# A change to a kernel

A Trainium2 kernel in raw Bass. Each change is traced through the code before it is run; then its result is given, and at the end why.

## The inputs

From the reference program:

~~~python
D_MODEL = 1024
BATCH = 1
SEQ = 256
DEPTH = 1
DEC_BATCH = 8
DEC_SEQ = 4
PAST_LEN = 1024
PAGE_SIZE = 128
MIX_W = D_MODEL
POOL_W = MIX_W // 2
POOL_WINDOWS = (2, 4, 8, 16)
N_POOL_GROUPS = 4
POOL_GW = POOL_W // N_POOL_GROUPS
POOL_STATE = 15
ATT_W = MIX_W - POOL_W
HEAD_DIM = 128
N_HEADS = ATT_W // HEAD_DIM
IDX_HEADS = 8
IDX_DIM = 64
TOPK_MAX = 256
ROPE_THETA = 10000.0
Q_BLOCK = 128
N_KEYS = 128
N_EXPERTS = N_KEYS * N_KEYS
PEER_HEADS = 8
PEER_TOPK = 16
PEER_QDIM = 256
PEER_HALF = PEER_QDIM // 2
PEER_BLOCK = 128
EPS = 1e-6
SPLIT_SIZES = (POOL_W, N_HEADS * HEAD_DIM, HEAD_DIM, HEAD_DIM, IDX_HEADS * IDX_DIM, IDX_DIM, IDX_HEADS)
IN_W = POOL_W + N_HEADS * HEAD_DIM + 2 * HEAD_DIM + IDX_HEADS * IDX_DIM + IDX_DIM + IDX_HEADS
kernel_name = "hybrid_pool_dsa_peer_step"
_drawn_inputs = setup_inputs
def setup_inputs(seed: int = 0) -> dict:
    key = jax.random.key(seed)
    ks = jax.random.split(key, 24)
    f32 = jnp.float32
    n_pages = PAST_LEN // PAGE_SIZE
    n_used = DEC_BATCH * n_pages
    n_pool = (n_used * 5 + 3) // 4
    nrm = lambda k, shape, s: jax.random.normal(k, shape, f32) * s
    perm = jax.random.permutation(ks[0], n_pool)[:n_used]
    return {
        "x_prompt": nrm(ks[1], (BATCH, SEQ, D_MODEL), 1.0),
        "x_sample": nrm(ks[2], (DEC_BATCH, DEC_SEQ, D_MODEL), 1.0),
        "cache_k": nrm(ks[3], (DEPTH, n_pool, PAGE_SIZE, HEAD_DIM), 1.0),
        "cache_v": nrm(ks[4], (DEPTH, n_pool, PAGE_SIZE, HEAD_DIM), 1.0),
        "cache_ik": nrm(ks[5], (DEPTH, n_pool, PAGE_SIZE, IDX_DIM), 1.0),
        "state_pool": nrm(ks[6], (DEPTH, DEC_BATCH, POOL_STATE, POOL_W), 1.0),
        "page_table": perm.reshape(DEC_BATCH, n_pages).astype(jnp.int32),
        "norm1_g": 1.0 + nrm(ks[7], (DEPTH, D_MODEL), 0.02),
        "w_in": nrm(ks[8], (DEPTH, D_MODEL, IN_W), D_MODEL ** -0.5),
        "q_norm_g": 1.0 + nrm(ks[9], (DEPTH, HEAD_DIM), 0.02),
        "k_norm_g": 1.0 + nrm(ks[10], (DEPTH, HEAD_DIM), 0.02),
        "w_pool": nrm(ks[11], (DEPTH, N_POOL_GROUPS, POOL_GW, POOL_GW), POOL_GW ** -0.5),
        "pool_scale": 1.0 + nrm(ks[12], (DEPTH, POOL_W), 0.1),
        "w_o": nrm(ks[13], (DEPTH, MIX_W, D_MODEL), MIX_W ** -0.5),
        "norm2_g": 1.0 + nrm(ks[14], (DEPTH, D_MODEL), 0.02),
        "w_pq": nrm(ks[15], (DEPTH, D_MODEL, PEER_HEADS * PEER_QDIM), D_MODEL ** -0.5),
        "sub_keys": nrm(ks[16], (DEPTH, PEER_HEADS, 2, N_KEYS, PEER_HALF), PEER_HALF ** -0.5),
        "expert_u": nrm(ks[17], (DEPTH, N_EXPERTS, D_MODEL), D_MODEL ** -0.5),
        "expert_v": nrm(ks[18], (DEPTH, N_EXPERTS, D_MODEL), 0.35),
    }
def setup_inputs(seed=0):
    import zlib
    import numpy as np
    out = dict(_drawn_inputs(seed))
    spreads = {}
    factors = {'q_norm_g': 5.968, 'norm2_g': 2.8}
    for name, (base, spread) in spreads.items():
        noise = np.random.default_rng([zlib.crc32(name.encode()), seed]).standard_normal(out[name].shape)
        drawn = base * np.exp(spread * noise) if base else spread * noise
        out[name] = __import__('jax').numpy.asarray(drawn.astype(out[name].dtype))
    for name, factor in factors.items():
        out[name] = (out[name] * factor).astype(out[name].dtype)
    return out
~~~

## The kernel

This version passes the check below. Parts that the changes do not touch are left out, as marked.

~~~python
from contextlib import ExitStack
import numpy as np
import concourse.bass as bass
from concourse import mybir
ALU = mybir.AluOpType
ACT = mybir.ActivationFunctionType
AX = mybir.AxisListType.X
F32 = mybir.dt.float32
F32R = mybir.dt.float32r
BF16 = mybir.dt.bfloat16
I32 = mybir.dt.int32
U32 = mybir.dt.uint32
P = 128
BANK = 512
# ... lines 15 to 19 left out
def shape_constants(SEQ, DB, DS, PAST, NH, HD, IH, ID, NST):
    NT = SEQ + DB * DS
# ... lines 22 to 48 left out
    fold = np.zeros((DB * DS, DB // 4, P), np.float32)
    own = np.zeros((P, DB // 4, DB), np.float32)
    for g in range(DB // 4):
        for j in range(4):
            for h in range(IH):
                for s in range(DS):
                    row = 32 * j + h * DS + s
                    fold[(4 * g + j) * DS + s, g, row] = 1.0
                    own[row, g, 4 * g + j] = 1.0
    iota = np.tile(np.arange(P, dtype=np.float32)[None], (P, 1))
    return dict(c_rope=rope, c_band=band, c_band_state=band_state, c_band_new=band_new, c_causal=causal,
                c_causal_new=causal_new, c_fold=fold, c_own=own, c_ident=np.eye(P, dtype=np.float32), c_iota=iota)
class Named(dict):
    def __init__(self, nc, ctx):
        self.nc, self.ctx = nc, ctx
    def __missing__(self, name):
        self[name] = self.ctx.enter_context(self.nc.semaphore(name))
        return self[name]
# ... lines 67 to 73 stand in the diff
    DS = k_sample.shape[2]
    D = x_t.shape[0] * x_t.shape[1]
    HD, PAGE = cache_kt.shape[2:]
    ID = cache_ikt.shape[2]
# ... lines 78 to 81 left out
    NH = (D - PW) // HD
    NK = keys_t.shape[2]
# ... lines 84 to 88 left out
    KC = D // P
    NS = DB * DS
    NT = SEQ + NS
# ... lines 92 to 106 left out
    psum = ctx.enter_context(nc.psum_tensor("psum", [P, 8, BANK], F32))
    base = (nc.sbuf_base + 63) // 64 * 64
    WORDS = (nc.sbuf_usable_end // 4) - base // 4 - 8
    high = [0]
    def at(name, off, shape, dt=F32):
        n = int(np.prod(shape[1:])) * (2 if dt == BF16 else 4)
        assert off * 4 + n <= WORDS * 4, (name, off, n, WORDS)
        high[0] = max(high[0], off * 4 + n)
        return nc.alloc_sbuf_tensor_at(name, shape, dt, offset=base + off * 4)
    cur = [0]
# ... lines 117 to 121 left out
    ident = take("ident", [P, P])
    iota16 = take("iota16", [P, P], BF16)
    gains = take("gains", [P, 2 * KC + NG])
    NU = NK
# ... lines 126 to 130 left out
    F0 = cur[0]
# ... lines 132 to 139 left out
    cur[0] = W0
# ... lines 141 to 143 left out
    band_state = take("band_state", [DB * NST, NG, NS])
    band_new = take("band_new", [NS, NG, NS])
# ... lines 146 to 153 left out
    diag0 = take("diag0", [P, IH, P])
    assert cur[0] <= W0 + DB * NPG * HD <= W0 + 3 * KC * ZQ
    cur[0] = W0 + DB * NPG * HD
    SLICES = 4
# ... lines 158 to 163 stand in the diff
    prob_p = take("prob_p", [P, NH, SEQ])
    sr_s = at("sr_s", cur[0], [P, 4, NK])
    probT = take("probT", [P, NPG, P])
# ... lines 167 to 169 left out
    cur[0] = Z0
# ... lines 171 to 173 left out
    iqT = at("iqT", A1, [P, IH // 2, SEQ])
    ikT_p = at("ikT_p", A1 + IH // 2 * SEQ, [P, SEQ])
    sq2 = at("sq2", A1, [P, KC, NT])
    h2 = take("h2", [P, KC, NT])
    xT = take("xT", [P, KC, NT])
    D0 = cur[0]
    dT = take("dT", [P, NG, NT])
    assert cur[0] <= F0 + NK * NT
    cur[0] = F0 + NK * NT
# ... lines 183 to 193 left out
    cur[0] = F0 + NK * NT + 8 * D
# ... lines 195 to 206 left out
    cur[0] = F0 + NK * NT + 10 * D
# ... lines 208 to 214 left out
    cur[0] = F0 + NK * NT + 10 * D + 2 * KC * NT
# ... lines 216 to 222 left out
    cur[0] = T0
# ... lines 224 to 228 left out
    cur[0] = Z0 + 2 * RSLOTS * NK
# ... lines 230 to 233 left out
    cur[0] = D0
# ... lines 235 to 237 left out
    assert cur[0] <= F0 + NK * NT
    cur[0] = F0
    RING = 4
    store = take("store", [P, NU, NT])
    w_raw = at("w_raw", cur[0], [P, RING, KC, P])
# ... lines 243 to 254 stand in the diff
    top_ps = psum[:, 0, 3 * P:3 * P + 3 * RH].rearrange("p (t h) -> p t h", t=3)
    sum_ps = psum[:, 0, 3 * P + 3 * RH:3 * P + 6 * RH].rearrange("p (t h) -> p t h", t=3)
# ... lines 257 to 263 stand in the diff
    def bc(ap, axis, n):
        a = ap.unsqueeze(axis)
# ... lines 266 to 272 stand in the diff
    K_POOL = DB * NPG - K_SP
    UNITS = ((0, 2), (0, 3), (0, 1), (1, 2), (1, 3), (1, 1), (0, 0), (1, 0))
    CHUNKS = (0, 2, 4, 6, 1, 3, 5, 7)
# ... lines 276 to 280 left out
    G_STEPS = NT // NB
    G_END = G_AT + G_STEPS
    LAST = 2 * NU
    assert G_AT % RING == 0 and G_END % RING == 0 and G_END <= NU - RING
    v_rows = expert_v.rearrange("a (n p) d -> (a n) p d", p=P)
    gain_loads = [(pages[0:1, :], page_table.rearrange("b n -> (b n)").unsqueeze(0)), (gains[:, :], gain_cols)]
    early_loads = [
        (rope[0:NS, 2, :], c_rope[SEQ:NT, :]), (rope[:, 0:2, :], c_rope[0:SEQ, :].rearrange("(t p) c -> p t c", p=P)),
# ... lines 289 to 298 left out
    def page_loads(eng, first, cache, dst, width, sem, pages_n):
        with eng.Fori(0, pages_n // 4) as i:
            pg = [eng.value_load(pages[0:1, bass.ds(4 * i + (first + u), 1)], min_val=0, max_val=NPOOL - 1)
                  for u in range(4)]
            for u in range(4):
                eng.dma_start(dst[:, bass.ds((4 * i + (first + u)) * width, width)],
                              cache[0, bass.ds(pg[u], 1), :, :].rearrange("a p d -> (a p) d")).then_inc(sem, 16)
    def ik_loads(eng, first, n, sem="ik_in"):
        page_loads(eng, first, cache_ikt, ikT[:].rearrange("p b k -> p (b k)"), PAGE, S[sem], n)
# ... lines 308 to 314 left out
    with nc.Block() as block:
        @block.sync
        def _(sp):
            for k in range(0, KC, 2):
                sp.dma_start(xT[:, k:k + 2, :], x_t[:, k:k + 2, :]).then_inc(S[f"x_in{k // 2}"], 16)
            sp.dma_start(ident[:], c_ident).then_inc(S["ident_in"], 16)
# ... lines 321 to 326 left out
            sp.dma_start(pool_sample[0, :, 0:NST - DS, :], state_pool[0, :, DS:NST, :]).then_inc(S["out_done"], 16)
# ... lines 328 to 371 left out
            sp.dma_start(pool_prompt[0, 0], z[P - NST:P, 1, 0:PW]).then_inc(S["rows_out"], 16)
# ... lines 373 to 384 left out
            def load_u(row, slot):
                sp.dma_start(w_raw[:, slot], expert_ut[bass.ds(row, 1)].rearrange("a p c j -> p (a c) j")
                             ).then_inc(w_in_ring[slot], 16)
            def load_v(row, slot):
                sp.dma_start(w_raw[:, slot].rearrange("p c j -> p (c j)"),
                             v_rows[bass.ds(row, 1)].rearrange("a p d -> (a p) d")).then_inc(w_in_ring[slot], 16)
# ... lines 391 to 395 left out
            for n in range(FRONT):
                sp.wait_ge(S["prod_done"], n + 1)
                load_u(n + RING, n % RING)
                if n % 3 == 1 and n < 9:
# ... lines 400 to 407 stand in the diff
                    load_u(RING * m + s, s)
            with sp.Fori(0, NU // RING) as m:
                for s in range(RING):
# ... lines 411 to 420 stand in the diff
                n = in_.shape[0]
                return pe.transpose(out, in_, ident[0:n, 0:n])
            pe.wait_ge(S["ones_set"], 1)
# ... lines 424 to 433 left out
            def z_prompt(i, first=0, last=KC):
                if i >= 4 and first == 0:
                    pe.wait_ge(S["zp_copied"], i - 3)
                for k in range(first, last):
# ... lines 438 to 440 left out
            for k in range(KC):
                pe.wait_ge(S["hT_ready"], k + 1)
                pe.wait_ge(S[f"w_in_in{k}"], 32)
                for j in range(4):
                    mm = pe.matmul(psum[32 * j:32 * j + 32, 0, 0:ZQ], hT[:, k, SEQ:NT],
                                   w_cols(j, k), start=(k == 0), stop=(k == KC - 1),
                                   tile_position=(0, 32 * j), skip_group_check=True)
# ... lines 448 to 453 left out
            def scores_s(g, q, keys, new, banks):
                for lo, w, bank in ((0, BANK, banks[0]), (BANK, BANK, banks[1]), (PAST, DS, banks[2])):
                    for j in range(4):
                        k = new(4 * g + j) if lo == PAST else keys(4 * g + j)[:, lo:lo + w]
                        mm = pe.matmul(psum[32 * j:32 * j + 32, bank, 0:w],
                                       q[:, 4 * g + j].rearrange("p h s -> p (h s)"), k, start=True, stop=True,
                                       skip_group_check=True, tile_position=(0, 32 * j))
# ... lines 461 to 472 left out
            tr(psum[:, 3, c0 + NH * n:c0 + (NH + 1) * n], z[0:n, 2, O_K:O_K + HD]).then_inc(S["heads_s_psum"], 1)
# ... lines 474 to 512 left out
            def prompt_idx(t):
# ... lines 514 to 516 left out
                for h in range(IH // 2):
                    for half in range(2):
                        rows = slice(ID * half, ID * (half + 1))
# ... lines 520 to 552 left out
            for g in range(NG):
# ... lines 554 to 557 left out
                pe.matmul(psum[:, bank, 0:REACH], z[:, 0, cols], band0[:, g, :], start=True, stop=False,
                          skip_group_check=True)
                pe.matmul(psum[:, bank, P:SEQ], z[:, 1, cols], band1[:, g, :], start=False, stop=True,
                          skip_group_check=True)
# ... lines 562 to 582 left out
            def wo_first(q):
                slice_in(q)
                for a in range(2):
                    c = CHUNKS[2 * q + a]
                    for k in range(4):
                        mm = pe.matmul(wo_bank(c), w_slice[:, q].rearrange("p (a k) j -> p a k j", a=2)[:, a, k, :],
                                       catT[:, k, 0:SEQ], start=(k == 0 and c % 2 == 0), stop=False,
                                       skip_group_check=True)
# ... lines 591 to 659 left out
            def sample_probs(g):
                pe.wait_ge(S["pnew_ready"], g + 1)
# ... lines 662 to 665 left out
                tr(psum[0:NS, 6 + g, P:2 * P], pnew[:, g, :]).then_inc(S["sT_psum"], 1)
            def sample_values(g):
                pe.wait_ge(S["v_in"], 16 * DB * NPG)
                pe.wait_ge(S["sT_copied"], g + 1)
                for n in range(-1, NPG):
                    for j in range(4):
                        rows = slice(32 * j, 32 * j + 32)
                        a, b = ((pnewT[:, g, rows], z[0:NS, 2, O_V:O_V + HD]) if n < 0 else
                                ((probT_s, probT)[g][:, n, rows], v_cache[:, 4 * g + j, n, :]))
                        mm = pe.matmul(psum[rows, 6 + g, 0:HD], a, b, start=(n < 0), stop=(n == NPG - 1),
                                       tile_position=(0, 32 * j), skip_group_check=True)
                mm.then_inc(S["ys_psum"], 1)
            def sample_heads():
                for g in range(2):
                    pe.wait_ge(S["ys_rows_copied"], g + 1)
                    tr(psum[:, 2 + g, 0:P], ys_rows[:, g, :]).then_inc(S["ysT_psum"], 1)
            def sample_wo():
                pe.wait_ge(S["w_o_in"], 16 * KC)
                pe.wait_ge(S["ys_copied"], 2)
                for k in range(KC):
                    for j in range(4):
                        mm = pe.matmul(psum[32 * j:32 * j + 32, 6, 0:2 * P], catT[:, k, SEQ:NT],
                                       w_o_sb[:, 4 * (k // 4) + j, :, k % 4, :], start=(k == 0), stop=(k == KC - 1),
                                       tile_position=(0, 32 * j), skip_group_check=True)
# ... lines 690 to 730 left out
            def rq_s(i):
# ... lines 732 to 735 left out
                for k in range(KC):
                    for j in range(4):
                        mm = pe.matmul(psum[32 * j:32 * j + 32, 6, 0:P], h2[:, k, SEQ:NT], w_slice[:, j, k, :],
                                       start=(k == 0), stop=(k == KC - 1), tile_position=(0, 32 * j),
                                       skip_group_check=True)
                mm.then_inc(S["rq_s_psum"], 1)
            def rq_s_t(i):
# ... lines 743 to 745 left out
                tr(psum[:, 7, 0:P], q_rows[:, i % 2, :]).then_inc(S["q_tr_psum"], 1)
            def rs_s(i):
                pe.wait_ge(S["q_tr_copied"], i + 1)
                for j in range(4):
                    mm = pe.matmul(psum[32 * i:32 * i + 32, 0, j * NK:(j + 1) * NK],
                                   q_tr[:, i % 2, 32 * j:32 * j + 32], keysT[:, 4 * i + j, :], start=True, stop=True,
                                   skip_group_check=True, tile_position=(0, 32 * i))
                mm.then_inc(S["rs_s_psum"], 1)
            def prod_u(s, n, free=True):
                pe.wait_ge(S["w_hi_ready"], n + 1)
                pe.wait_ge(S["w_lo_ready"], n + 1)
                if free:
                    pe.wait_ge(S["act_free"], n - 3)
                i = 0
                for c in range(KC):
                    for a, b in ((w_hi, h_hi), (w_hi, h_lo), (w_lo, h_hi)):
# ... lines 762 to 764 left out
                mm.then_inc(S["prod_done"], 1)
            def spread(s, k, free=True):
                pe.wait_ge(S["hot_ready"], k + 1)
                if free:
                    pe.wait_ge(S["g_done"], k - 1)
                for b in range(NB):
# ... lines 771 to 776 stand in the diff
                if n == 2:
                    pe.wait_ge(S["rs_copied"], 4)
                prod_u(n % RING, n, n >= RING)
                if n < 12 and n % 3 == 1:
                    rq_s(n // 3)
                if n < 12 and n % 3 == 2:
# ... lines 783 to 791 stand in the diff
                for a in range(3):
                    mm = tr(psum[0:m, SLOT_BANKS[t], a * P:(a + 1) * P],
                            slots[:, t, a].rearrange("p h k -> p (h k)")[:, 0:m])
                mm.then_inc(S["slots_psum"], 1)
            with pe.Fori(SLOTS_AT // RING, G_AT // RING) as m:
# ... lines 797 to 802 left out
            with pe.Fori(G_AT // RING + 1, G_END // RING) as m:
                for s in range(RING):
                    prod_u(s, RING * m + s)
                    spread(s, RING * m + (s - G_AT))
            with pe.Fori(G_END // RING, NU // RING) as m:
                for s in range(RING):
# ... lines 809 to 826 stand in the diff
                    mm.then_inc(S["prod_done"], 1)
            for s in range(RING):
                prod_v(s, s, first=(s == 0))
            with pe.Fori(1, NU // RING - 1) as m:
                for s in range(RING):
                    prod_v(s, RING * m + s)
            for s in range(RING):
                prod_v(s, NU - RING + s, last=(s == RING - 1))
        @block.scalar
        def _(act):
            def copy(out, in_):
                return act.activation(out, in_, ACT.Copy)
            for c in range(KC):
                act.wait_ge(S[f"x_in{c // 2}"], 16)
                act.activation(sq[:, c, :], xT[:, c, :], ACT.Square).then_inc(S["sq_ready"], 1)
# ... lines 842 to 849 left out
            def copy_z(i):
                t, j = UNITS[i]
                act.wait_ge(S["zp_done"], i + 1)
                copy(z[:, t, ZQ * j:ZQ * (j + 1)], psum[:, 4 + (i + 1) % 4, 0:ZQ]).then_inc(S["zp_copied"], 1)
# ... lines 854 to 857 left out
            def copy_heads(t):
# ... lines 859 to 864 left out
                copy(qkT[:, 0:NH, cols], psum[:, 0, :].rearrange("p (h t) -> p h t", h=NH)).then_inc(S["heads_copied"], 1)
# ... lines 866 to 880 left out
            copy(w_fold[:].rearrange("p a b -> p (a b)"), psum[:, 2, 0:2 * NS]).then_inc(S["w_fold_copied"], 1)
# ... lines 882 to 887 left out
            copy(score_s[:, PAST:KEYS], psum[0:NS, 2, 0:DS]).then_inc(S["score_s_copied"], 1)
# ... lines 889 to 892 left out
            def idx_relu(t):
                act.wait_ge(S["idx_psum"], t + 1)
                out = (rel_p0, rel_p1)[t][:].rearrange("p h k -> p (h k)")
                rows = (psum[:, 5:7, :], psum[:, 0:4, :])[t].rearrange("p a b -> p (a b)")
                act.activation(out, rows, ACT.Relu).then_inc(S["idx_relu"], 1)
# ... lines 898 to 901 left out
            for g in range(NG):
                act.wait_ge(S["pool_d_psum"], g + 1)
                copy(dT[:, g, :], psum[:, 4 + (g + 1) % 4, 0:NT]).then_inc(S["pool_d_copied"], 1)
# ... lines 905 to 936 left out
            for i, c in enumerate(CHUNKS):
                act.wait_ge(S["x1_prompt"], i + 1)
                act.activation(sq2[:, c, 0:SEQ], xT[:, c, 0:SEQ], ACT.Square).then_inc(S["sq2_ready"], 1)
            act.wait_ge(S["rstd2_half"], 1)
            act.activation(rstd_a[:, 0:SEQ], rstd_b[:, 0:SEQ], ACT.Sqrt).then_inc(S["rstd2_root"], 1)
            def copy_log(g):
# ... lines 943 to 945 left out
                copy(log_s[:, g, PAST:KEYS], psum[:, few, 0:DS]).then_inc(S["log_s_copied"], 1)
            def split_w(s, q, n, free=True):
                act.wait_ge(w_in_ring[s], 16 * q)
                if free:
                    act.wait_ge(S["prod_done"], n - 3)
                copy(w_hi[:, s], w_raw[:, s]).then_inc(S["w_hi_ready"], 1)
            def copy_q(r):
# ... lines 953 to 955 left out
                copy(q_ring[:, r % 2, :], psum[:, r % 2, 0:SEQ]).then_inc(S["rq_copied"], 1)
# ... lines 957 to 960 left out
            def copy_sT(g):
# ... lines 962 to 964 left out
                copy(pnewT[:, g, :], psum[0:NS, 6 + g, P:2 * P]).then_inc(S["sT_copied"], 1)
# ... lines 966 to 970 left out
            copy(h_hi[:, :, 0:SEQ], h2[:, :, 0:SEQ]).then_inc(S["h_hi_p"], 1)
# ... lines 972 to 988 left out
            for g in range(2):
                act.wait_ge(S["ys_psum"], g + 1)
                copy(ys_rows[:, g, :], psum[:, 6 + g, 0:HD]).then_inc(S["ys_rows_copied"], 1)
# ... lines 992 to 999 left out
            copy(wo_rows[:].rearrange("p a b -> p (a b)"), psum[:, 6, 0:2 * P]).then_inc(S["wo_rows_copied"], 1)
            act.wait_ge(S["x1_ready"], 1)
            act.activation(sq2[:, :, SEQ:NT], xT[:, :, SEQ:NT], ACT.Square).then_inc(S["sq2_s_ready"], 1)
# ... lines 1003 to 1007 left out
            copy(h_hi[:, :, SEQ:NT], h2[:, :, SEQ:NT]).then_inc(S["h_hi_s"], 1)
# ... lines 1009 to 1014 left out
            def ahead(m, s, free=True):
                n = RING * m + s
                act.wait_ge(S["prod_done"], n + 1)
                act.activation(store[:, bass.ds(n, 1)].rearrange("p a t -> p (a t)"), psum[:, 2 + s, 0:NT], ACT.Gelu
                               ).then_inc(S["act_free"], 1)
                next_w(s, m, n, free)
            def gated(m, s, done=NT):
                n = RING * m + s
                act.wait_ge(S["prod_done"], n + 1)
                a = act.activation(psum[:, 2 + s, 0:done], psum[:, 2 + s, 0:done], ACT.Gelu)
                if done < NT:
                    a = act.activation(store[:, n, done:NT], psum[:, 2 + s, done:NT], ACT.Gelu)
                a.then_inc(S["act_ready"], 1)
                next_w(s, m, n)
            for n in range(FRONT):
                ahead(n // RING, n % RING, n > 0)
                if n < 12 and n % 3 == 1:
# ... lines 1032 to 1035 left out
                    copy(q_rows[:, i % 2, :], psum[:, 6, 0:P]).then_inc(S["rq_s_copied"], 1)
                if n < 12 and n % 3 == 2:
                    i = n // 3
                    act.wait_ge(S["q_tr_psum"], i + 1)
# ... lines 1040 to 1045 stand in the diff
            with act.Fori(FRONT // RING, EXP_AT // RING) as m:
                for s in range(RING):
                    ahead(m, s)
            act.wait_ge(S["rexp_in"], 3)
# ... lines 1050 to 1054 left out
            with act.Fori(EXP_AT // RING, SLOTS_AT // RING) as m:
                for s in range(RING):
                    ahead(m, s)
            for t in range(3):
                act.wait_ge(S["slots_psum"], t + 1)
                if t < 2:
                    for i, dst in enumerate((iT, jT, wT)):
                        a = copy(dst[:, t * P:(t + 1) * P], psum[:, SLOT_BANKS[t], i * P:(i + 1) * P])
                else:
                    for j in range(4):
                        for i, dst in enumerate((iT, jT, wT)):
                            a = copy(dst[32 * j:32 * j + 32, SEQ:NT],
                                     psum[0:32, SLOT_BANKS[t], i * P + 32 * j:i * P + 32 * j + 32])
                a.then_inc(S["slots_copied"], 1)
            with act.Fori(SLOTS_AT // RING, G_AT // RING) as m:
                for s in range(RING):
                    ahead(m, s)
            for k in range(G_STEPS):
                gated((G_AT + k) // RING, k % RING, weighed(k))
            with act.Fori(G_END // RING, NU // RING - 1) as m:
                for s in range(RING):
                    gated(m, s)
# ... lines 1077 to 1083 stand in the diff
                if s >= 2:
                    act.wait_ge(S["g_done"], G_STEPS)
                    high_ag(s - 2, s - 2, False)
            act.wait_ge(S["act_free"], NU)
            for s in range(RING):
                high_ag((s + 2) % RING, s + 2, s >= 2)
                next_w(s, NU // RING, NU + s)
            with act.Fori(1, NU // RING - 1) as m:
                for s in range(RING):
                    high_ag((s + 2) % RING, RING * m + (s + 2))
                    next_w(s, m + NU // RING, RING * m + (NU + s))
            m = NU // RING - 1
            for s in range(RING):
                if s < 2:
                    high_ag((s + 2) % RING, RING * m + s + 2)
                if s < 1:
                    next_w(s, m + NU // RING, RING * m + NU + s)
        @block.gpsimd
        def _(pool):
# ... lines 1103 to 1115 left out
            for i, t in enumerate(ORDER):
# ... lines 1117 to 1135 left out
                if i == 0:
                    pool.wait_ge(S["idx_rope_done"], 1)
                    for g in range(2):
                        pool.tensor_tensor(fold_iw[:, g, :].rearrange("t (j h s) -> t j h s", j=4, s=DS),
                                           fold[:, g, :].rearrange("t (j h s) -> t j h s", j=4, s=DS),
                                           iw[0:NS, 2, :].unsqueeze(1).unsqueeze(3).to_broadcast([NS, 4, IH, DS]),
                                           ALU.mult).then_inc(S["fold_iw_ready"], 1)
            def k_loads(first, n):
                page_loads(pool, first, cache_kt, kT[:].rearrange("p b k -> p (b k)"), PAGE, S["k_in_pool"], n)
# ... lines 1145 to 1147 left out
            pool.tensor_tensor(diag0[:], bc(ident[:], 1, IH), bc(iw[:, 0, :], 2, P), ALU.mult
                               ).then_inc(S["diag_ready"], 1)
            pool.tensor_tensor(diag1[:], bc(ident[:], 1, IH), bc(iw[:, 1, :], 2, P), ALU.mult
# ... lines 1151 to 1153 left out
            def v_loads(first, n):
                page_loads(pool, first, cache_v, v_cache[:].rearrange("p b n d -> p (b n d)"), HD, S["v_in"], n)
            pool.wait_ge(S["pool_y_psum"], NG)
            v_loads(0, V_FIRST)
# ... lines 1158 to 1163 stand in the diff
                pool.wait_ge(S["w_hi_ready"], n + 1)
                pool.tensor_tensor(w_lo[:, s], w_raw[:, s], w_hi[:, s].bitcast(F32), ALU.subtract
                                   ).then_inc(S["w_lo_ready"], 1)
            low_w(0, 0)
            pool.wait_ge(S["h_hi_s"], 1)
            pool.tensor_tensor(h_lo[:, :, SEQ:NT], h2[:, :, SEQ:NT], h_hi[:, :, SEQ:NT].bitcast(F32), ALU.subtract
                               ).then_inc(S["h_lo_s"], 1)
# ... lines 1171 to 1179 stand in the diff
            def settle(ins):
                steps[0] += 1
                ins.then_inc(S["dve_step"], 1)
                dve.wait_ge(S["dve_step"], steps[0])
            def inverse_mean(out, in_, n, half):
                settle(dve.tensor_scalar(out, in_, 1.0 / n, EPS, ALU.mult, ALU.add))
                dve.reciprocal(out, out).then_inc(half, 1)
            dve.wait_ge(S["ssq_done"], 1)
            inverse_mean(rstd_b[:, :], psum[:, 4, 0:NT], D, S["rstd_half"])
# ... lines 1189 to 1192 left out
            for c in range(KC):
                dve.scalar_tensor_tensor(hT[:, c, :], xT[:, c, :], gains[:, c:c + 1], rstd_a[:, :], ALU.mult,
                                         ALU.mult).then_inc(S["hT_ready"], 1)
            def rope_qk(i):
# ... lines 1197 to 1218 left out
                dve.tensor_tensor(x[:, :, 1], tmp[2], tmp[3], ALU.add).then_inc(S["rope_done"], 1)
# ... lines 1220 to 1231 left out
            def max_p(t):
                dve.wait_ge(S["log_p_psum"], t + 1)
                rows = (psum[:, 2, :].rearrange("p (h k) -> p h k", h=NH) if t == 0 else
# ... lines 1235 to 1260 left out
            def add_wo(i):
                c = CHUNKS[i]
                dve.wait_ge(S["wo_psum"], i + 1)
                dve.tensor_tensor(xT[:, c, 0:SEQ], xT[:, c, 0:SEQ], psum[:, 4 + c // 2, (c % 2) * SEQ:(c % 2 + 1) * SEQ],
                                  ALU.add).then_inc(S["x1_prompt"], 1)
# ... lines 1266 to 1286 left out
            dve.scalar_tensor_tensor(bias_s[:, PAST:KEYS], work_s[:, PAST:KEYS], NEG, causal_new[:, :], ALU.mult,
                                     ALU.add).then_inc(S["bias_s_ready"], 1)
# ... lines 1289 to 1297 left out
            for g in range(2):
# ... lines 1299 to 1301 left out
                dve.tensor_tensor(pnew[:, g, :].rearrange("p (b s) -> p b s", b=DB), bc(own[:, g, :], 2, DS),
                                  bc(log_s[:, g, PAST:KEYS], 1, DB), ALU.mult).then_inc(S["pnew_ready"], 1)
# ... lines 1304 to 1388 left out
            def hots(k):
                token = slice(NB * k, NB * (k + 1))
# ... lines 1391 to 1394 left out
                dve.tensor_tensor(eq_ps, bc(iota_ps, 1, NB), bc(iT[:, token], 2, NU), ALU.is_equal
# ... lines 1396 to 1398 left out
                dve.tensor_tensor(i_hot[:, k % 2], eq_ps, bc(wT[:, token], 2, NU), ALU.mult
                                  ).then_inc(S["hot_ready"], 1)
            def gate(s, n, steps, done=NT):
                dve.wait_ge(S["act_ready"], n - (G_AT - 1))
                dve.wait_ge(S["g_done"], steps)
                row = store[:, bass.ds(n, 1)].rearrange("p a t -> p (a t)")[:, 0:done]
                dve.tensor_tensor(row, psum[:, 2 + s, 0:done], row, ALU.mult).then_inc(S["act_free"], 1)
            def weigh(k):
                n = G_AT + k
# ... lines 1408 to 1414 stand in the diff
                dve.tensor_tensor(part[:, 0:n], g[:, 0:n], part[:, 0:n], ALU.mult).then_inc(S["g_done"], 1)
            hots(0)
            for k in range(G_STEPS):
                n = G_AT + k
                if k + 1 < G_STEPS:
# ... lines 1420 to 1423 left out
            gate(RING - 1, G_END - 1, G_STEPS)
            with dve.Fori(G_END // RING, NU // RING - 1) as m:
                for s in range(RING):
                    gate(s, RING * m + s, G_STEPS)
            def low_ag(s, v, free=True):
# ... lines 1429 to 1437 stand in the diff
                    low_ag(s - 2, s - 2, False)
            for s in range(2, RING):
                low_ag(s, s)
# ... lines 1441 to 1451 stand in the diff
    import concourse.bacc as bacc
    from concourse.bass_utils import run_bass_kernel_spmd
    nc = bacc.Bacc("TRN2", target_bir_lowering=False, num_devices=1)
    a = {n: np.ascontiguousarray(inputs[n]) for n in _INS}
    SEQ, D = inputs["x_prompt"].shape[1:]
    DB, DS, _ = inputs["x_sample"].shape
    _, _, PAGE, HD = inputs["cache_k"].shape
    ID = inputs["cache_ik"].shape[3]
    NST, PW = a["state_pool"].shape[2:]
    NH = (D - PW) // HD
    IH = (inputs["w_in"].shape[2] - PW - NH * HD - 2 * HD - ID) // (ID + 1)
    PAST = a["page_table"].shape[1] * PAGE
    KC = D // P
    def cols(w):
        return np.ascontiguousarray(w.reshape(KC, P, -1, P).transpose(2, 1, 0, 3))
    def per_part(g):
        return g.reshape(-1, P).T
    x = np.concatenate([inputs["x_prompt"].reshape(SEQ, D), inputs["x_sample"].reshape(DB * DS, D)])
    a["x_t"] = np.ascontiguousarray(x.reshape(SEQ + DB * DS, KC, P).transpose(2, 1, 0))
    a["cache_kt"] = np.ascontiguousarray(inputs["cache_k"].transpose(0, 1, 3, 2))
    a["cache_ikt"] = np.ascontiguousarray(inputs["cache_ik"].transpose(0, 1, 3, 2))
    a["gain_cols"] = np.ascontiguousarray(np.concatenate(
        [per_part(inputs["norm1_g"]), per_part(inputs["norm2_g"]), per_part(inputs["pool_scale"])], axis=1))
    heads = np.concatenate([np.tile(inputs["q_norm_g"], (NH, 1)), inputs["k_norm_g"]])
    a["head_gains"] = np.ascontiguousarray(np.tile(heads[None], (P, 1, 1)))
    pairs = np.stack([cols(inputs["w_o"][0])[list(pair)] for pair in ((0, 2), (4, 6), (1, 3), (5, 7))])
    a["w_o_half"] = np.ascontiguousarray(np.concatenate(
        [pairs[:, :, :, 4 * h:4 * h + 4].transpose(0, 2, 1, 3, 4) for h in range(2)]).reshape(8, P, KC, P))
    w_in = inputs["w_in"][0]
    a["w_in_blocks"] = np.ascontiguousarray(np.roll(w_in.reshape(KC, P, 4, -1), -1, axis=2))
    a["w_pq_cols"] = cols(inputs["w_pq"][0])
    keys = inputs["sub_keys"][0]
# ... lines 1484 to 1490 stand in the diff
    args = {n: nc.dram_tensor(n, v.shape, mybir.dt.from_np(v.dtype), kind="ExternalInput").ap() for n, v in a.items()}
    for n, shape in outs:
# ... lines 1493 to 1497 stand in the diff
~~~

## The check

Each version is built for the chip and then run in the instruction-level simulator with its race detector on. The run must end, and the outputs must be finite and agree with the reference within bounds. A version can fail by a data race, a semaphore race, a deadlock, NaN or inf, wrong values, a read of memory that it has not written, or a refusal by the build. The simulator fills memory that was never written with NaN and refuses most reads of bytes that still belong to an earlier tile. The race detector takes semaphore waits and drains, with what follows from them, as order. Queue order serves between TensorE's matmuls and transposes, except in the row-tile case below; on another engine it does not order a compute instruction's write after an earlier compute instruction's read, whatever the distance. It also counts as data races, when nothing orders them, two engines on one PSUM bank and 32-partition quadrant, reads included; two matmuls from different row tiles of one tiling mode into one bank and quadrant; and two Pool instructions in which different Q7 cores both read or both write the same 16 partitions, the cores being counted from each operand's start partition. A wait on an engine's compute instruction covers its earlier compute instructions. Most reads of SBUF or PSUM bytes last written under another tensor's name are refused, padding included.

## Change 1, to the kernel above

~~~diff
--- before.py
+++ after.py
@@ -67,7 +67,7 @@
 def hybrid_kernel(nc, x_t, cache_kt, cache_v, cache_ikt, state_pool, page_table, gain_cols, head_gains,
                   w_in_blocks, w_pool, w_o_half, w_pq_cols, keys_t, expert_ut, expert_v, c_rope, c_band, c_band_state, c_band_new, c_causal, c_causal_new,
                   c_fold, c_own, c_ident, c_iota,
-                  y_t, k_prompt, v_prompt, ik_prompt, pool_prompt,
+                  y_rows, y_rows_s, k_prompt, v_prompt, ik_prompt, pool_prompt,
                   k_sample, v_sample, ik_sample, pool_sample):
     DB, NPG = page_table.shape
     SEQ = k_prompt.shape[2]
@@ -158,6 +158,8 @@
     EARLY = 1
     assert cur[0] + (EARLY + 1) * KC * P <= W0 + 3 * KC * ZQ
     diag1 = at("diag1", cur[0] + EARLY * KC * P, [P, IH, P])
+    x_rows = at("x_rows", cur[0], [P, 2, D])
+    x_rows_s = at("x_rows_s", cur[0] + 2 * D, [P, 2 * P])
     w_slice = take("w_slice", [P, SLICES, KC, P])
     rwork = at("rwork", cur[0], [P, 2, 4, NK])
     probT_s = at("probT_s", cur[0], [P, NPG, P])
@@ -243,12 +245,15 @@
     w_lo = take("w_lo", [P, RING, KC, P], F32R)
     w_hi = take("w_hi", [P, RING, KC, P], F32R)
     NB = 4
-    ag_hi = at("ag_hi", cur[0], [P, RING, NT], F32R)
-    ag_lo = at("ag_lo", cur[0] + RING * NT, [P, 2, NT], F32R)
+    ag_hi = at("ag_hi", cur[0], [P, RING, SEQ], F32R)
+    ag_lo = at("ag_lo", cur[0] + RING * SEQ, [P, 2, SEQ], F32R)
+    ag_s = at("ag_s", cur[0] + (RING + 2) * SEQ, [P, 2, NS])
     j_hot = take("j_hot", [P, 2, NB, P])
     i_hot = take("i_hot", [P, 2, NB, NU])
-    x_res = at("x_res", cur[0], [P, KC, NT])
+    x_res = at("x_res", cur[0], [P, 2, D])
+    x_res_s = at("x_res_s", cur[0] + 2 * D, [P, 2 * P])
     h_hi = take("h_hi", [P, KC, NT], F32R)
+    w_lo_v = at("w_lo_v", cur[0], [P, 2, KC, P], F32R)
     h_lo = take("h_lo", [P, KC, NT], F32R)
     iota_ps = psum[:, 0, 0:P]
     fab_ps = psum[:, 0, P:P + 2 * RH * TK].rearrange("p (c n) -> p c n", c=2)
@@ -257,7 +262,8 @@
     sib_ps = psum[:, 1, 0:RSLOTS * TK].rearrange("p (r a) -> p r a", a=TK)
     fab_int = psum[:, 1, RSLOTS * TK:RSLOTS * TK + 2 * RH * TK].bitcast(U32).rearrange("p (c n) -> p c n", c=2)
     eq_ps = psum[:, 1, :].rearrange("p (b i) -> p b i", b=NB)
-    x1_save = nc.dram_tensor("x1_save", [P, KC, NT], F32, kind="Internal").ap()
+    x1_save = nc.dram_tensor("x1_save", [P, 2, D], F32, kind="Internal").ap()
+    x1_save_s = nc.dram_tensor("x1_save_s", [P, 2 * P], F32, kind="Internal").ap()
     S = Named(nc, ctx)
     w_slice_in = [ctx.enter_context(nc.semaphore(f"w_slice_in{i}")) for i in range(SLICES)]
     w_in_ring = [ctx.enter_context(nc.semaphore(f"w_in_ring{i}")) for i in range(RING)]
@@ -266,7 +272,9 @@
         shape = list(a.shape)
         shape[axis] = n
         return a.to_broadcast(shape)
-    FRONT = 16
+    FRONT = 24
+    X_ROWS_AT = (13, 15, 17, 19, 21)
+    Y_ORDER = ((0, 0), (0, 1), (1, 0), (1, 1))
     SPAN = (P, SEQ)
     W_IK = (24, 24, 16)
     K_SP = 44
@@ -400,8 +408,10 @@
                     q = Q_SAMPLE + SLICES * (n // 3 + 1)
                     for i in range(SLICES):
                         load_slice(q + i)
-                if n == 11:
-                    sp.dma_start(x1_save, xT[:]).then_inc(S["x1_saved"], 16)
+                if n == FRONT - 1:
+                    sp.wait_ge(S["x_rows_copied"], len(X_ROWS_AT))
+                    sp.dma_start(x1_save, x_rows[:]).then_inc(S["x1_saved"], 16)
+                    sp.dma_start(x1_save_s, x_rows_s[:]).then_inc(S["x1_saved"], 16)
             with sp.Fori(FRONT // RING + 1, NU // RING) as m:
                 for s in range(RING):
                     sp.wait_ge(S["prod_done"], RING * m + (s - RING + 1))
@@ -411,10 +421,14 @@
                     sp.wait_ge(S["prod_done"], RING * m + (NU + s - RING + 1))
                     load_v(RING * m + s, s)
             sp.dma_start(x_res[:], x1_save).then_inc(S["x_res_in"], 16)
-            for c in range(0, KC, 2):
-                sp.wait_ge(S["y_added"], c + 2)
-                sp.dma_start(y_t[:, c:c + 2, :], x_res[:, c:c + 2, :]).then_inc(S["out_done"], 16)
-            sp.wait_ge(S["out_done"], 16 * (1 + KC // 2))
+            sp.dma_start(x_res_s[:], x1_save_s).then_inc(S["x_res_in"], 16)
+            sp.wait_ge(S["y_added"], 1)
+            sp.dma_start(y_rows_s, x_res_s[:]).then_inc(S["out_done"], 16)
+            for i, (t, h) in enumerate(Y_ORDER):
+                sp.wait_ge(S["y_added"], i + 2)
+                sp.dma_start(y_rows[:, t, BANK * h:BANK * (h + 1)], x_res[:, t, BANK * h:BANK * (h + 1)]
+                             ).then_inc(S["out_done"], 16)
+            sp.wait_ge(S["out_done"], 16 * (2 + len(Y_ORDER)))
         @block.tensor
         def _(pe):
             def tr(out, in_):
@@ -771,6 +785,18 @@
                     mm = pe.matmul(psum[:, 6 + s % 2, b * NU:(b + 1) * NU], j_hot[:, s % 2, b, :],
                                    i_hot[:, s % 2, b, :], start=True, stop=True, skip_group_check=True)
                 mm.then_inc(S["g_psum"], 1)
+            def x1_rows(i):
+                if i >= 2:
+                    pe.wait_ge(S["x_rows_copied"], i - 1)
+                for q in range(4):
+                    if i < 4:
+                        mm = tr(psum[:, 6 + i % 2, q * P:(q + 1) * P], xT[:, 4 * (i % 2) + q, (i // 2) * P:(i // 2 + 1) * P])
+                        continue
+                    for a in range(2):
+                        mm = pe.matmul(psum[32 * q:32 * q + 32, 6, a * P:(a + 1) * P], xT[:, 2 * q + a, SEQ:NT],
+                                       ident[:, :], start=True, stop=True, tile_position=(0, 32 * q),
+                                       skip_group_check=True)
+                mm.then_inc(S["x_rows_psum"], 1)
             pe.wait_ge(S["h_lo_p"], 1)
             pe.wait_ge(S["h_lo_s"], 1)
             for n in range(FRONT):
@@ -783,9 +809,12 @@
                     rq_s_t(n // 3)
                 if 3 <= n < 13 and n % 3 == 0:
                     rs_s(n // 3 - 1)
+                if n in X_ROWS_AT:
+                    x1_rows(X_ROWS_AT.index(n))
             with pe.Fori(FRONT // RING, SLOTS_AT // RING) as m:
                 for s in range(RING):
                     prod_u(s, RING * m + s)
+            pe.wait_ge(S["x_rows_copied"], len(X_ROWS_AT))
             for t in range(3):
                 pe.wait_ge(S["slots_ready"], t + 1)
                 m = P if t < 2 else 2 * TK
@@ -809,18 +838,28 @@
                     prod_u(s, RING * m + s)
             def prod_v(s, v, first=False, last=False):
                 pe.wait_ge(S["w_hi_ready"], v + (NU + 1))
-                pe.wait_ge(S["w_lo_ready"], v + (NU + 1))
                 pe.wait_ge(S["ag_hi_ready"], v + 1)
                 pe.wait_ge(S["ag_lo_ready"], v + 1)
-                for c in range(KC):
-                    if first and c == 0:
-                        pe.wait_ge(S["g_done"], G_STEPS)
-                    if first and c >= 4:
-                        pe.wait_ge(S["act_free"], NU + (c - 7))
-                    i = 0
-                    for a, b in ((w_hi, ag_hi[:, s, :]), (w_hi, ag_lo[:, s % 2, :]), (w_lo, ag_hi[:, s, :])):
-                        mm = pe.matmul(psum[:, (c + 6) % 8, 0:NT], a[:, s, c, :], b, start=(first and i == 0), stop=(last and i == 2), skip_group_check=True)
-                        i += 1
+                if first:
+                    pe.wait_ge(S["g_done"], G_STEPS)
+                    pe.wait_ge(S["act_free"], NU - 3)
+                for j in range(4):
+                    mm = pe.matmul(psum[32 * j:32 * j + 32, 2, 0:2 * P], ag_s[:, s % 2, :],
+                                   w_raw[:, s, 2 * j:2 * j + 2, :].rearrange("p c d -> p (c d)"), start=first,
+                                   stop=last, tile_position=(0, 32 * j), skip_group_check=True)
+                if last:
+                    mm.then_inc(S["y_psum"], 1)
+                def v_term(i, a, b, start=False, stop=False):
+                    t, h = Y_ORDER[i]
+                    return pe.matmul(psum[:, (i + 6) % 8, :], a[:, t * P:(t + 1) * P],
+                                     b[:, 4 * h:4 * h + 4, :].rearrange("p c d -> p (c d)"), start=start, stop=stop,
+                                     skip_group_check=True)
+                for i in range(4):
+                    v_term(i, ag_hi[:, s, :], w_hi[:, s], start=first)
+                    v_term(i, ag_lo[:, s % 2, :], w_hi[:, s])
+                pe.wait_ge(S["w_lo_ready"], v + (NU + 1))
+                for i in range(4):
+                    mm = v_term(i, ag_hi[:, s, :], w_lo_v[:, s % 2], stop=last)
                     if last:
                         mm.then_inc(S["y_psum"], 1)
                 if not last:
@@ -1040,6 +1079,14 @@
                     if i >= 2:
                         act.wait_ge(S["rs_s_psum"], i - 1)
                     copy(q_tr[:, i % 2, :], psum[:, 7, 0:P]).then_inc(S["q_tr_copied"], 1)
+                if n in X_ROWS_AT:
+                    i = X_ROWS_AT.index(n)
+                    act.wait_ge(S["x_rows_psum"], i + 1)
+                    if i < 4:
+                        a = copy(x_rows[:, i // 2, BANK * (i % 2):BANK * (i % 2 + 1)], psum[:, 6 + i % 2, :])
+                    else:
+                        a = copy(x_rows_s[:, :], psum[:, 6, 0:2 * P])
+                    a.then_inc(S["x_rows_copied"], 1)
                 if n == 13:
                     act.wait_ge(S["rs_s_psum"], 4)
                     copy(sr_s[:].rearrange("p a b -> p (a b)"), psum[:, 0, :]).then_inc(S["sr_s_copied"], 1)
@@ -1077,7 +1124,7 @@
             def high_ag(s, v, free=True):
                 if free:
                     act.wait_ge(S["prod_done"], v + (NU - 3))
-                copy(ag_hi[:, s, :], store[:, bass.ds(v, 1)].rearrange("p a t -> p (a t)")
+                copy(ag_hi[:, s, :], store[:, bass.ds(v, 1)].rearrange("p a t -> p (a t)")[:, 0:SEQ]
                      ).then_inc(S["ag_hi_ready"], 1)
             for s in range(RING):
                 gated(NU // RING - 1, s)
@@ -1158,6 +1205,7 @@
             pool.wait_ge(S["log_p_psum"], 2)
             v_loads(V_FIRST, DB * NPG - V_FIRST)
             pool.wait_ge(S["h_hi_p"], 1)
+            pool.wait_ge(S["pnew_ready"], 2)
             pool.tensor_tensor(h_lo[:, :, 0:SEQ], h2[:, :, 0:SEQ], h_hi[:, :, 0:SEQ].bitcast(F32), ALU.subtract
                                ).then_inc(S["h_lo_p"], 1)
             def low_w(s, n):
@@ -1171,9 +1219,19 @@
             low_w(1, 1)
             low_w(2, 2)
             low_w(3, 3)
-            with pool.Fori(1, LAST // RING) as m:
+            with pool.Fori(1, NU // RING) as m:
                 for s in range(RING):
                     low_w(s, RING * m + s)
+            def low_v(s, v, done):
+                pool.wait_ge(S["w_hi_ready"], v + (NU + 1))
+                pool.wait_ge(S["prod_done"], done)
+                pool.tensor_tensor(w_lo_v[:, s % 2], w_raw[:, s], w_hi[:, s].bitcast(F32), ALU.subtract
+                                   ).then_inc(S["w_lo_ready"], 1)
+            for s in range(RING):
+                low_v(s, s, NU + max(s - 1, 0))
+            with pool.Fori(1, NU // RING) as m:
+                for s in range(RING):
+                    low_v(s, RING * m + s, RING * m + (NU + s - 1))
         @block.vector
         def _(dve):
             steps = [0]
@@ -1408,7 +1466,7 @@
                 dve.wait_ge(S["g_psum"], k + 1)
                 if k == 0:
                     dve.wait_ge(S["act_free"], n)
-                    dve.wait_ge(S["x1_saved"], 16)
+                    dve.wait_ge(S["x1_saved"], 32)
                 g = psum[:, 6 + k % 2, :].rearrange("p (b i) -> p i b", i=NU)
                 part = store[:, :, NB * k:NB * (k + 1)]
                 dve.tensor_copy(part[:, n:NU], g[:, n:NU])
@@ -1429,9 +1487,10 @@
                 dve.wait_ge(S["ag_hi_ready"], v + 1)
                 if free:
                     dve.wait_ge(S["prod_done"], v + (NU - 1))
-                dve.tensor_tensor(ag_lo[:, s % 2, :],
-                                  store[:, bass.ds(v, 1)].rearrange("p a t -> p (a t)"),
-                                  ag_hi[:, s, :].bitcast(F32), ALU.subtract).then_inc(S["ag_lo_ready"], 1)
+                row = store[:, bass.ds(v, 1)].rearrange("p a t -> p (a t)")
+                dve.tensor_copy(ag_s[:, s % 2, :], row[:, SEQ:NT])
+                dve.tensor_tensor(ag_lo[:, s % 2, :], row[:, 0:SEQ], ag_hi[:, s, :].bitcast(F32), ALU.subtract
+                                  ).then_inc(S["ag_lo_ready"], 1)
             for s in range(RING):
                 gate(s, NU - RING + s, G_STEPS)
                 if s >= 2:
@@ -1441,11 +1500,13 @@
             with dve.Fori(1, NU // RING) as m:
                 for s in range(RING):
                     low_ag(s, RING * m + s)
-            dve.wait_ge(S["x_res_in"], 16)
-            for c in range(KC):
-                dve.wait_ge(S["y_psum"], c + 1)
-                dve.tensor_tensor(x_res[:, c, :], x_res[:, c, :], psum[:, (c + 6) % 8, 0:NT], ALU.add
-                                  ).then_inc(S["y_added"], 1)
+            dve.wait_ge(S["x_res_in"], 32)
+            dve.wait_ge(S["y_psum"], 1)
+            dve.tensor_tensor(x_res_s[:, :], x_res_s[:, :], psum[:, 2, 0:2 * P], ALU.add).then_inc(S["y_added"], 1)
+            for i, (t, h) in enumerate(Y_ORDER):
+                dve.wait_ge(S["y_psum"], i + 2)
+                rows = x_res[:, t, BANK * h:BANK * (h + 1)]
+                dve.tensor_tensor(rows, rows, psum[:, (i + 6) % 8, :], ALU.add).then_inc(S["y_added"], 1)
     ctx.close()
 _INS = ["cache_v", "state_pool", "page_table", "w_pool", "expert_v"]
 def kernel(**inputs):
@@ -1484,7 +1545,7 @@
     a["keys_t"] = np.ascontiguousarray(keys.reshape(-1, keys.shape[2], HD).transpose(2, 0, 1))
     a["expert_ut"] = np.ascontiguousarray(inputs["expert_u"].reshape(-1, P, KC, P).transpose(0, 3, 2, 1))
     a.update(shape_constants(SEQ, DB, DS, PAST, (D - PW) // HD, HD, IH, ID, NST))
-    outs = [("y_t", (P, D // P, SEQ + DB * DS)),
+    outs = [("y_rows", (P, 2, D)), ("y_rows_s", (P, 2 * P)),
             ("k_prompt", (1, 1, SEQ, HD)), ("v_prompt", (1, 1, SEQ, HD)), ("ik_prompt", (1, 1, SEQ, ID)),
             ("pool_prompt", (1, 1, NST, PW)), ("k_sample", (1, DB, DS, HD)), ("v_sample", (1, DB, DS, HD)),
             ("ik_sample", (1, DB, DS, ID)), ("pool_sample", (1, DB, NST, PW))]
@@ -1493,5 +1554,6 @@
         args[n] = nc.dram_tensor(n, shape, F32, kind="ExternalOutput").ap()
     hybrid_kernel(nc, **args)
     r = run_bass_kernel_spmd(nc, [a], core_ids=[0])
-    y = np.ascontiguousarray(r.results[0]["y_t"].transpose(2, 1, 0)).reshape(SEQ + DB * DS, D)
-    return (y[:SEQ].reshape(1, SEQ, D), y[SEQ:].reshape(DB, DS, D)) + tuple(r.results[0][n] for n, _ in outs[1:])
+    y = np.ascontiguousarray(r.results[0]["y_rows"].transpose(1, 0, 2)).reshape(1, SEQ, D)
+    y_s = np.ascontiguousarray(r.results[0]["y_rows_s"].reshape(4, DB * DS, 2 * P).transpose(1, 0, 2))
+    return (y, y_s.reshape(DB, DS, D)) + tuple(r.results[0][n] for n, _ in outs[2:])
~~~

### Trace

1. Hunks in order.
   - Signature and `outs`: `y_t` becomes `y_rows` [P,2,D] and `y_rows_s` [P,2P].
   - `x_rows` and `x_rows_s` are laid over `w_slice`.
   - `ag_hi` and `ag_lo` shrink to SEQ. `ag_s` is new, `x_res` is reshaped, and `w_lo_v` is placed at the start of `h_lo`.
   - `x1_save` is split into two DRAM tensors.
   - FRONT goes from 16 to 24.
   - SP saves x1 at n = 23, and its tail is reordered.
   - PE gains `x1_rows` (banks 6, 7), and `prod_v` is rewritten for banks 6, 7, 0, 1, 2.
   - ACT copies `x_rows`, and `high_ag` is cut to SEQ.
   - Pool gains a `pnew_ready` wait and `low_v`.
   - DVE waits for `x1_saved` 32, writes `ag_s`, and gets a new final add.
   - The host code reassembles y.

2. Layout. `w_raw = at(... cur[0] ...)` does not advance `cur`, so `w_lo` takes the same bytes and the u phase subtracts in place. After `store` (36864 words) come `w_lo` 4096, `w_hi` 4096, `j_hot` 1024, `i_hot` 1024, `h_hi` 2304 and `h_lo` 2304. `w_lo_v` is 2·8·128 = 2048 words inside `h_lo`. `x_res` 2048 plus `x_res_s` 256 fill exactly the 2304 words of `h_hi`. `ag_s` lies at words 1536 to 1600, the start of `i_hot[1]`. None of these enlarges the total.

3. Does `low_v` overwrite `h_lo` while PE still reads it? `low_v(0,0,NU)` waits `prod_done` 128, after the last `prod_u`, and v = 1 waits 128 as well. v = 2 waits 129 (`prod_v(0)` done, slot 0), and v = 3 waits 130. In the loop, v = 64 waits 191, so `prod_v(62)` is done. v = 127 waits 254, and `prod_v(125)` supplies it. The last `prod_v` does not increment, and nobody needs its count. The slots are safe.

4. Counts of `w_lo_ready`. `low_w` gives 4 + 4·31 = 128, then `low_v` gives 128 more. PE waits v + 129. Pool's wait for 128 is met by the last `prod_u`, before `prod_v(0)`, so Pool waiting for 128 and PE waiting for 129 do not form a cycle.

5. The fp32 sample matmul reads `w_raw[:, s]`, which must still hold the loaded v rows. Pool no longer writes there in the v phase, because its output is `w_lo_v`. The load is covered by `w_hi_ready` v + 129, since ACT waits `w_in_ring[s]` before that copy. The reload of slot s waits `prod_done` for v − 4, which sits on the last `v_term`, after the sample matmuls and after the wait on Pool's read. Operands are F32 with F32 for the sample and F32R with F32R for the rest; `w_lo_v` and `ag_hi` are written as F32R.

6. `ag_s`: the DVE `tensor_copy` precedes the instruction carrying `ag_lo_ready`, so PE's wait v + 1 covers both. For reuse, v = 2 waits 129 and v = 127 waits 254, so the reader of v − 2 is done. Could the first write hit `i_hot[1]` while `spread` reads it? DVE has itself waited `g_psum` for every step before `g_done` reaches G_STEPS. The store row it reads is ordered through `ag_hi_ready`: ACT waited `g_done`, and from v = 2 on `act_free` NU.

7. Banks in `prod_v`. `(i + 6) % 8` gives 6, 7, 0, 1, which were gate and hot banks; `g_done` G_STEPS covers DVE's use of them. Bank 2 last held row NU − 4, and `act_free` NU − 3 is exactly that row's release. Each `v_term` output is 512 fp32, one bank. The four column tiles of bank 2 write separate quadrants, each with its own `start=first`, and the Trainium skill's PSUM page says a first matmul clears only the bank × quadrants written. Each of the other banks holds one group with one start.

8. `y_psum` counts: one for bank 2, then four, with DVE waiting 1 and then 2 to 5. When DVE reads bank 6, PE is on bank 7 or later. `y_added` reaches 5, and SP waits 1, then 2 to 5. `out_done`: `pool_sample` 1, `y_rows_s` 1 and four pieces make 6 = 2 + 4.

9. `x1_rows` on banks 6 and 7. i = 0 comes at n = 13, after `rq_s(3)` at n = 10. `rq_s_t(3)` at n = 11 transposes `q_rows`, which ACT copied from bank 6; the wait itself is in lines 743 to 745, left out. i = 1 uses bank 7, and `rs_s(3)` at n = 12 waited `q_tr_copied` 4. i = 2, 3, 4 wait for copies 1, 2, 3, so the bank's previous user is out. Before the slots and `spread`, PE waits all five. ACT's new copy at n = 13 needs `x_rows_psum` 1, which PE issues without waiting for ACT's step 13.

10. Values. Prompt: chunk 4·(i%2) + q goes to column 512·(i%2) + 128q. Sample: chunk 2q + a goes to partition block q, columns 128a. `y_rows_s.reshape(4, 32, 256).transpose(1, 0, 2)` matches, and `load_v` keeps d contiguous. `x_rows` and `x_rows_s` are fully written before their DMA.

11. `x_rows` over `w_slice`. The last slice loads are issued at n = 7 and read by `rq_s(3)`; ACT copied that result, so its write at n = 13 follows the reads. How long do the bytes stay free? They start at W0 + 8192. ACT's `ahead` rows below G_AT run without waiting for `x1_saved`; only DVE's first `weigh` waits 32. G_END ≤ 124 and 72 steps give G_AT ≤ 52, that is 14976 words past F0. So W0 ≥ F0 + 6784 is enough. W0, T0 and G_AT are in left-out lines, so this is not settled here. An 8192-word cache ahead of W0 would fit the store's extent.

12. xT is read by PE until n = 21, where previously a DMA read it from n = 11. The printed release is the `x1_saved` wait in `weigh`, and it now follows the copies too, through SP's `x_rows_copied` wait. DRAM `x1_save` is read back only after `prod_done` beyond NU, which follows `g_done` and so `x1_saved` 32.

13. FRONT = 24: SP loads 4 to 27, and its loop starts at m = 7 with row 28 waiting 25. ACT and PE loops start at m = 6. EXP_AT and SLOTS_AT must be above 24, but their lines are left out. Pool's added `pnew_ready` wait concerns DVE work placed before the PE front; no printed line makes it need `h_lo`.

14. Weighing: no printed line breaks an order, a count or a value. The riskiest access is `w_lo_v` over `h_lo`, closed by `pool.wait_ge(S["prod_done"], done)`. The residual risk is where `x_rows` lies against early store rows. A pass is forecast.

Verdict before the run: it passes the check (chance of passing: 77 in 100).

### Result

The version passed the check. It also gave the right result on a Trainium2 chip.

## Why change 1 passed

A near version read memory that it had not written, or went out of bounds:

~~~text
RuntimeError: Attempt to read data for sbuf tensor w_raw_139 (id: 96) accessed memory that's potentially conflicting with
  - w_lo_140 (line 115, 
~~~

From that version to this one:

~~~diff
--- before.py
+++ after.py
@@ -254,6 +254,6 @@
     x_res_s = at("x_res_s", cur[0] + 2 * D, [P, 2 * P])
     h_hi = take("h_hi", [P, KC, NT], F32R)
+    w_lo_v = at("w_lo_v", cur[0], [P, 2, KC, P], F32R)
     h_lo = take("h_lo", [P, KC, NT], F32R)
-    print("WORDS",WORDS,"high",high[0]/4,"F0",F0,"end",cur[0])
     iota_ps = psum[:, 0, 0:P]
     fab_ps = psum[:, 0, P:P + 2 * RH * TK].rearrange("p (c n) -> p c n", c=2)
@@ -839,5 +839,4 @@
             def prod_v(s, v, first=False, last=False):
                 pe.wait_ge(S["w_hi_ready"], v + (NU + 1))
-                pe.wait_ge(S["w_lo_ready"], v + (NU + 1))
                 pe.wait_ge(S["ag_hi_ready"], v + 1)
                 pe.wait_ge(S["ag_lo_ready"], v + 1)
@@ -851,11 +850,15 @@
                 if last:
                     mm.then_inc(S["y_psum"], 1)
-                for i, (t, h) in enumerate(Y_ORDER):
-                    tokens = slice(t * P, (t + 1) * P)
-                    parts = ((ag_hi[:, s, tokens], w_hi), (ag_hi[:, s, tokens], w_lo), (ag_lo[:, s % 2, tokens], w_hi))
-                    for k, (a, b) in enumerate(parts):
-                        mm = pe.matmul(psum[:, (i + 6) % 8, :], a,
-                                       b[:, s, 4 * h:4 * h + 4, :].rearrange("p c d -> p (c d)"),
-                                       start=(first and k == 0), stop=(last and k == 2), skip_group_check=True)
+                def v_term(i, a, b, start=False, stop=False):
+                    t, h = Y_ORDER[i]
+                    return pe.matmul(psum[:, (i + 6) % 8, :], a[:, t * P:(t + 1) * P],
+                                     b[:, 4 * h:4 * h + 4, :].rearrange("p c d -> p (c d)"), start=start, stop=stop,
+                                     skip_group_check=True)
+                for i in range(4):
+                    v_term(i, ag_hi[:, s, :], w_hi[:, s], start=first)
+                    v_term(i, ag_lo[:, s % 2, :], w_hi[:, s])
+                pe.wait_ge(S["w_lo_ready"], v + (NU + 1))
+                for i in range(4):
+                    mm = v_term(i, ag_hi[:, s, :], w_lo_v[:, s % 2], stop=last)
                     if last:
                         mm.then_inc(S["y_psum"], 1)
@@ -1217,7 +1220,17 @@
             low_w(2, 2)
             low_w(3, 3)
-            with pool.Fori(1, LAST // RING) as m:
+            with pool.Fori(1, NU // RING) as m:
                 for s in range(RING):
                     low_w(s, RING * m + s)
+            def low_v(s, v, done):
+                pool.wait_ge(S["w_hi_ready"], v + (NU + 1))
+                pool.wait_ge(S["prod_done"], done)
+                pool.tensor_tensor(w_lo_v[:, s % 2], w_raw[:, s], w_hi[:, s].bitcast(F32), ALU.subtract
+                                   ).then_inc(S["w_lo_ready"], 1)
+            for s in range(RING):
+                low_v(s, s, NU + max(s - 1, 0))
+            with pool.Fori(1, NU // RING) as m:
+                for s in range(RING):
+                    low_v(s, RING * m + s, RING * m + (NU + s - 1))
         @block.vector
         def _(dve):
~~~

The easiest place to break is the new sample matmul in `prod_v`, whose moving operand is `w_raw[:, s, 2 * j:2 * j + 2, :]`. `w_raw = at("w_raw", cur[0], ...)` does not advance `cur`, so `take("w_lo", ...)` gets the same bytes.

In the near version Pool's loop `with pool.Fori(1, LAST // RING) as m:` ran `low_w` through the v phase too. That writes `w_lo[:, s]` over the v rows in place, and PE waited for `w_lo_ready` before its matmuls. The sample matmul then read, under the name `w_raw`, bytes last written as `w_lo`. The message names exactly that pair, and the check's rule on bytes written under another tensor's name decides it.

Here `low_v` writes `w_lo_v[:, s % 2]`, placed over `h_lo`, so `w_raw` keeps the rows. `pool.wait_ge(S["prod_done"], done)` starts at 128, after the last `prod_u` read of `h_lo`, and later protects the two slots: v = 2 waits 129. `w_lo_ready` is waited before the `w_lo_v` terms.

Before the change `prod_v` read only `w_hi` and `w_lo`, so the in-place subtraction was harmless. On a chip the near version would have multiplied by the residual instead of the row (not run).

The trace in hindsight. Step 5 decided it: "Pool no longer writes there in the v phase, because its output is `w_lo_v`", resting on the overlap found in step 2. Step 3 closes the new overlap with `h_lo`.

Step 11 is too narrow: "W0 ≥ F0 + 6784 is enough" counts only rows below G_AT. `gated` also writes `store[:, n, done:NT]` without waiting for `x1_saved`. `prod_u`'s wait for `act_free` n − 3 stops it after row G_AT + 3 at the latest, so with `weighed(k)` (left out) below NT and G_AT = 52 a sufficient bound is 56 · 288 − 8192 = 7936. The wait for `g_done` k − 1 in `spread` may stop it a row sooner; the PE lines of the first gate steps are left out.

Steps 9, 11 and 13 rested partly on left-out lines. The result settles, for this run, the doubts about W0, EXP_AT and SLOTS_AT.

To carry over. When a change makes an engine read a raw buffer that another engine overwrites in place under a second name, check in each phase where that second name's output goes, and that its new home has no reader left.
